# A change to a kernel

A Trainium2 kernel in raw Bass. Each change is traced through the code before it is run; then its result is given, and at the end why.

## The inputs

From the reference program:

~~~python
D_MODEL = 2048
BATCH = 1
SEQ = 128
DEPTH = 1
DEC_BATCH = 1
DEC_SEQ = 256
PAST_LEN = 128
GRID_W = 64
D_MIX = D_MODEL
D_A = D_MIX // 2
D_B = D_MIX - D_A
HEAD_A = 64
H_A = D_A // HEAD_A
CHUNK = 128
H_B = 8
HEAD_B = D_B // H_B
LORA_W = 64
LORA_A = 64
N_SHIFT = 4 * D_A + 2 * LORA_W + 2 * LORA_A
P_IN = N_SHIFT + 2 * D_B
PK_HEADS = 8
D_KEY = 256
HALF_KEY = D_KEY // 2
N_KEYS = 128
N_EXPERTS = N_KEYS * N_KEYS
TOPK = 16
TOKEN_BLOCK = 128
EPS = 1e-6
GN_EPS = 64e-5
kernel_name = "hybrid_rwkv7_chunkgmlp_peer_diffusion_step"
F32 = jnp.float32
_drawn_inputs = setup_inputs
def setup_inputs(seed: int = 0) -> dict:
    key = jax.random.key(seed)
    ks = jax.random.split(key, 40)
    nrm = lambda i, shape, s: jax.random.normal(ks[i], shape, F32) * s
    D = D_MODEL
    return {
        'x_prompt': nrm(0, (BATCH, SEQ, D), 1.0),
        'x_sample': nrm(1, (DEC_BATCH, DEC_SEQ, D), 1.0),
        'c': nrm(2, (DEC_BATCH, D), 1.0),
        'state_fwd': nrm(3, (DEC_BATCH, DEPTH, H_A, HEAD_A, HEAD_A), 0.5),
        'state_bwd': nrm(4, (DEC_BATCH, DEPTH, H_A, HEAD_A, HEAD_A), 0.5),
        'c_ctx': nrm(5, (D,), 1.0),
        'w_ada': nrm(6, (DEPTH, D, 6 * D), 0.5 * D ** -0.5),
        'b_ada': nrm(7, (DEPTH, 6 * D), 0.02),
        'g_pre1': 1.0 + nrm(8, (DEPTH, D), 0.02),
        'g_post1': 1.0 + nrm(9, (DEPTH, D), 0.02),
        'g_pre2': 1.0 + nrm(10, (DEPTH, D), 0.02),
        'g_post2': 1.0 + nrm(11, (DEPTH, D), 0.02),
        'w_in': nrm(12, (DEPTH, D, P_IN), D ** -0.5),
        'mu_shift': jax.random.uniform(ks[13], (DEPTH, N_SHIFT), F32),
        'w0': nrm(14, (DEPTH, 2, D_A), 0.5),
        'w2': nrm(15, (DEPTH, 2, LORA_W, D_A), 0.1),
        'a0': nrm(16, (DEPTH, 2, D_A), 0.3),
        'a2': nrm(17, (DEPTH, 2, LORA_A, D_A), 0.5 * LORA_A ** -0.5),
        'k_k': 0.85 + nrm(18, (DEPTH, D_A), 0.05),
        'k_a': 1.0 + nrm(19, (DEPTH, D_A), 0.05),
        'r_k': nrm(20, (DEPTH, H_A, HEAD_A), 0.1),
        'ln_x_w': 1.0 + nrm(21, (DEPTH, D_A), 0.02),
        'ln_x_b': nrm(22, (DEPTH, D_A), 0.02),
        'ln_v_w': 1.0 + nrm(23, (DEPTH, D_B), 0.02),
        'ln_v_b': nrm(24, (DEPTH, D_B), 0.02),
        'w_s': nrm(25, (DEPTH, H_B, CHUNK, CHUNK), CHUNK ** -0.5),
        'b_s': 1.0 + nrm(26, (DEPTH, H_B, CHUNK), 0.02),
        'w_out': nrm(27, (DEPTH, D_MIX, D), D_MIX ** -0.5),
        'w_query': nrm(28, (DEPTH, D, PK_HEADS * D_KEY), D ** -0.5),
        'sub_keys': nrm(29, (DEPTH, 2, PK_HEADS, N_KEYS, HALF_KEY), HALF_KEY ** -0.5),
        'expert_u': nrm(30, (DEPTH, N_EXPERTS, D), D ** -0.5),
        'expert_v': nrm(31, (DEPTH, N_EXPERTS, D), D ** -0.5),
    }
def setup_inputs(seed=0):
    import zlib
    import numpy as np
    out = dict(_drawn_inputs(seed))
    spreads = {}
    factors = {'state_fwd': 4.32,
     'state_bwd': 3.625,
     'g_post2': 8.0,
     'ln_x_w': 3.137,
     'ln_x_b': 3.403,
     'ln_v_w': 3.161,
     'ln_v_b': 3.412,
     'b_s': 3.206}
    for name, (base, spread) in spreads.items():
        noise = np.random.default_rng([zlib.crc32(name.encode()), seed]).standard_normal(out[name].shape)
        drawn = base * np.exp(spread * noise) if base else spread * noise
        out[name] = jnp.asarray(drawn.astype(out[name].dtype))
    for name, factor in factors.items():
        out[name] = (out[name] * factor).astype(out[name].dtype)
    return out
~~~

## The kernel

This version passes the check below. Parts that the changes do not touch are left out, as marked.

~~~python
from contextlib import ExitStack
import numpy as np
import concourse.bass as bass
from concourse import mybir
F32 = mybir.dt.float32
F32R = mybir.dt.float32r
U32 = mybir.dt.uint32
I32 = mybir.dt.int32
ALU = mybir.AluOpType
ACT = mybir.ActivationFunctionType
AX = mybir.AxisListType
P = 128
D = 2048
KD = D // P
CTX, LAT = 128, 256
T = CTX + LAT
# ... lines 17 to 22 left out
PAIRS = DA // P
# ... lines 24 to 27 left out
TOPK = 16
NK = 128
SLOTS = PKH * TOPK
# ... lines 31 to 72 left out
    def __init__(self, sem, start=0):
        self.sem, self.v = sem, start
class Chain:
    def __init__(self, eng, tally, it=None, per=0):
        self.eng, self.t, self.it, self.per, self.n = eng, tally, it, per, 0
    def at(self, n):
# ... lines 79 to 84 left out
    def wait(self, n=None):
        self.eng.wait_ge(self.t.sem, self.at(self.n if n is None else n))
# ... lines 87 to 100 left out
    def wait(self, eng, it, n):
        assert 1 <= n <= self.per, (n, self.per)
        eng.wait_ge(self.t.sem, it * self.per + self.t.v + n)
# ... lines 104 to 107 left out
def build_program(nc, x_t, c_t, cols_in, tables_in, spread_in, w_ada, w_in, w2a2, w_s, b_s, state_t, w_out, w_query,
                  keys_t, expert_u, expert_v, u_rows, y_out, state_out):
    ctx = ExitStack()
    def sem(name, start=0):
# ... lines 112 to 114 left out
    with ctx:
        ps = ctx.enter_context(nc.psum_tensor("ps", [P, 8, 512], F32))
# ... lines 117 to 119 left out
        mod = sb(ctx, "mod", [P, 96, 2])
# ... lines 121 to 123 left out
        def table(name):
            n = TABLE_NAMES.index(name)
            return tab[:, n, :] if n < NTAB else scan_tab[:, n - NTAB, :]
# ... lines 127 to 151 left out
        class Stream:
# ... lines 153 to 160 left out
            def first(self, sp, weights):
# ... lines 162 to 170 left out
            def high(self, act, it, n):
# ... lines 172 to 176 left out
                nc.scalar.activation(self.parts[n % len(self.parts)][0], self.raw[u], ACT.Copy).then_inc(hi_ready.sem, 1)
# ... lines 178 to 203 left out
            def two_drains(self, eng, parts, split, drains):
                first, both = parts[0] // RING, (parts[0] + parts[1]) // RING
                for start, end, drain in ((0, first, drains[0]), (first, both - 1, drains[1])):
# ... lines 207 to 228 left out
        ADA_FRONT = 32
        ada_used, ada_out, ada_turned = sem("ada_used"), sem("ada_out"), sem("ada_turned")
        ctx_modulated = sem("ctx_modulated")
        def ada_block(pe, c, w, bank, at, first=True, last=True):
            for k in range(KD):
                group = slice(32 * (k % 4), 32 * (k % 4) + 32)
                done = pe.matmul(ps[group, bank, at:at + P], c[:, k, :], w[:, k, :],
                                 start=(first and k < 4), stop=(last and k >= KD - 4))
            done.then_inc(ada_used.sem, 1)
# ... lines 238 to 250 left out
        class Modulate:
# ... lines 252 to 255 left out
            def vector(self, dve):
# ... lines 257 to 261 left out
                def context(k):
                    dve.wait_ge(dve_to_act.sem, dve_to_act.v + k + 1)
                    nc.vector.tensor_scalar(dst[:, k, 0:CTX], dst[:, k, 0:CTX], mod[:, self.scale_at + k, 0:1],
                                            mod[:, self.shift_at + k, 0:1], ALU.mult, ALU.add).then_inc(ctx_modulated.sem, 1)
# ... lines 266 to 274 left out
            def scalar(self, act):
                dst = self.dst
                ch = Chain(act, act_chain)
                for k in range(KD):
# ... lines 279 to 283 left out
                    nc.scalar.activation(hhi[:, k, :], dst[:, k, :], ACT.Copy).then_inc(act_to_dve.sem, 1)
# ... lines 285 to 289 left out
        with ExitStack() as s_scope, nc.Block() as block:
# ... lines 291 to 308 left out
            NADA = 6
# ... lines 310 to 312 left out
            at = NADA * KD * P
# ... lines 314 to 319 left out
            def _(sp):
# ... lines 321 to 323 left out
                for n in range(ADA_FRONT):
# ... lines 325 to 328 left out
                    if n >= NADA:
                        sp.wait_ge(ada_used.sem, n - NADA + 1)
# ... lines 331 to 338 left out
            def _(pe):
                pe.sem_inc(product_ready.sem, CREDIT)
                def turn(n):
                    block = FRONT_ORDER[n]
                    pe.wait_ge(ada_out.sem, n + 1)
                    pe.matmul(ps[:, SUM_BANK[part_of[n // 2]], 2 * block:2 * block + 2], ada_rows[:, n % 2, :],
                              table("pick")[:, 0:2], start=True, stop=True).then_inc(ada_turned.sem, 1)
# ... lines 346 to 358 left out
                for n in range(ADA_FRONT):
                    pe.wait_ge(ada_in[n % NADA].sem, 16 * (n // NADA + 1))
                    if n >= 2:
                        pe.wait_ge(ada_out.sem, n - 1)
# ... lines 363 to 384 left out
            def _(act):
# ... lines 386 to 394 left out
                def modulate(k):
# ... lines 396 to 401 left out
                    nc.scalar.activation(hhi[:, k, :], hf[:, k, :], ACT.Copy).then_inc(act_to_dve.sem, 1)
                for n in range(ADA_FRONT):
                    act.wait_ge(ada_used.sem, n + 1)
                    if n >= 2:
                        act.wait_ge(ada_turned.sem, n - 1)
                    nc.scalar.activation(ada_rows[:, n % 2, :], ps[:, 2 + n % 2, 0:P], ACT.Copy).then_inc(ada_out.sem, 1)
# ... lines 408 to 419 left out
                def drain_shift(it, u):
# ... lines 421 to 426 left out
                    nc.scalar.activation(grid[:, u, 1:GRID_H + 1, 1:GRID_W + 1],
                                         ps[:, u, CTX:T].rearrange("p (h w) -> p h w", w=GRID_W),
                                         ACT.Copy).then_inc(bank_free.sem, 1)
# ... lines 430 to 435 left out
            def _(dve):
# ... lines 437 to 455 left out
                def finish(part):
                    a, end = part_of.index(part), PART_ENDS[part]
                    size = end - a
                    dve.wait_ge(ada_turned.sem, 2 * end)
                    for first in (a, KD + a):
                        m = mod[:, first:first + size, :]
                        ch.done(nc.vector.tensor_tensor(
                            m, ps[:, SUM_BANK[part], 2 * first:2 * (first + size)].rearrange("p (j s) -> p j s", s=2),
                            col("b_ada", first, size).rearrange("p (j o) -> p j o", o=1).to_broadcast([P, size, 2]), ALU.add))
# ... lines 465 to 474 left out
                for k in range(KD):
                    first = part_of.index(part_of[k])
                    if k == first:
                        finish(part_of[k])
                    dve.wait_ge(dve_to_act.sem, dve_to_act.v + k + 1)
                    nc.vector.tensor_scalar(hf[:, k, 0:CTX], hf[:, k, 0:CTX], mod[:, KD + k, 0:1],
                                            mod[:, k, 0:1], ALU.mult, ALU.add).then_inc(ctx_modulated.sem, 1)
                    if k >= first + 2:
                        low(k - 2)
                    if k + 1 == PART_ENDS[part_of[k]]:
                        for i in range(max(first, k - 1), k + 1):
# ... lines 486 to 510 left out
            for r in range(NADA):
                ada_in[r].v = 16 * len(range(r, ADA_FRONT, NADA))
# ... lines 513 to 516 left out
        ada_buf = [x[:, :, :].rearrange("p k t -> p (k t)")[:, r * KD * P:(r + 1) * KD * P].rearrange("p (k c) -> p k c", k=KD)
                   for r in range(3)]
        mod_landed = raw_landed[RING:RING + 3]
        c32_ready, ada_kept = sem("c32_ready"), sem("ada_kept")
# ... lines 521 to 538 left out
        gates_in, gates = signal("gates_in", 4), signal("gates", 4)
# ... lines 540 to 543 left out
        def zb(first, it):
            return z[:, bass.ds(it + first, 1), :].rearrange("p o t -> p (o t)")
        def colr(name, it, more=0):
            return cols[:, bass.ds(it + (COLS[name][0] + more), 1)]
        def front_sums(pe, it, n, banks=(6, 7)):
            if n == 0:
                pe.wait_ge(lora_landed.sem, it * 16 + 16)
            if n >= 2:
                gates.wait(pe, it, n - 1)
            r = slice(64 * (n // 2), 64 * (n // 2) + 64)
            gates_in.inc(pe.matmul(ps[:, banks[n % 2], 0:T], lora[r, n % 2, :], z[r, (Z_LW, Z_LA)[n % 2], :], start=True, stop=True))
        def front_gates(act, it, d, banks=(6, 7)):
            gates_in.wait(act, it, 2 * d + 1)
            gates.inc(nc.scalar.activation(sg[d][:, :], ps[:, banks[0], 0:T], ACT.Sigmoid, bias=colr("w0", it, PAIRS * d)))
            gates_in.wait(act, it, 2 * d + 2)
            gates.inc(nc.scalar.activation(aa[d][:, :], ps[:, banks[1], 0:T], ACT.Sigmoid, bias=colr("a0", it, PAIRS * d)))
# ... lines 560 to 566 left out
        def front_step(dve, it, n):
            d = n // 4 if n < 8 else (n - 8) // 5
            fc = Chain(dve, front_chain, it, FRONT)
            if n < 8:
                k = n % 4
                fc.n = 7 * d + (0, 3, 4, 7)[k]
                if k == 0:
                    gates.wait(dve, it, 2 * d + 1)
                    if d:
                        fc.wait(7)
                    for i in range(TILES):
                        c = slice(i * P, (i + 1) * P)
                        fc.done(nc.vector.tensor_tensor_scan(cum[:, c], table("ones"), sg[d][:, c], 0.0, ALU.mult, ALU.add))
# ... lines 580 to 590 left out
            else:
                k = (n - 8) % 5
                fc.n = 14 + 3 * d + k
                if k == 0:
                    gates.wait(dve, it, 2 * d + 2)
# ... lines 596 to 609 left out
        with ExitStack() as c_scope, nc.Block() as block:
# ... lines 611 to 625 left out
            def _(sp):
# ... lines 627 to 630 left out
                for r in range(3):
                    sp.dma_start(ada_buf[r], w_ada[ADA_FRONT + r]).then_inc(mod_landed[r].sem, 16)
            @block.tensor
            def _(pe):
                for j in range(HB):
                    last = pe.matmul(ps[:, 0, 0:T], table("mean_db"), vz[:, j, :], start=(j == 0), stop=(j == HB - 1))
                last.then_inc(pe_to_dve.sem, 1)
                for j in range(PAIRS):
                    pe.wait_ge(squared.sem, j + 1)
                    last = pe.matmul(ps[0:16, 6, 0:T], table("heads16")[:, 16 * j:16 * j + 16], norm[:, j, :],
                                     start=(j == 0), stop=(j == PAIRS - 1))
                last.then_inc(squares_sum.sem, 1)
                for j in range(HB):
                    pe.wait_ge(act_to_pe.sem, act_to_pe.v + j // 2 + 1)
                    last = pe.matmul(ps[:, 1, 0:T], table("mean_db"), wide[:, j, :], start=(j == 0), stop=(j == HB - 1))
                last.then_inc(pe_to_act.sem, 1)
                pe.wait_ge(loads.sem, loads.v + 48)
                def turn(j):
# ... lines 649 to 652 left out
                    for c in range(TILES):
                        last = pe.transpose(ps[:, 2 + u, c * P:(c + 1) * P], vn[:, u, c * P:(c + 1) * P], table("ident"))
# ... lines 655 to 686 left out
            def _(act):
# ... lines 688 to 703 left out
                def copy(j):
# ... lines 705 to 707 left out
                    nc.scalar.activation(vt[:, j % RING, :], ps[:, 2 + j % RING, 0:T], ACT.Copy).then_inc(vt_ready.sem, 1)
# ... lines 709 to 773 left out
        with ExitStack() as d_scope, nc.Block() as block:
            def buf(name, shape):
                return sb(d_scope, name, shape)
            GR = 4
# ... lines 778 to 783 left out
            G = buf("G", [P, GR, TILES, 4, P])
            free = wide[:, :, :].rearrange("p b t -> p (b t)").rearrange("p (n g a t) -> p n g a t", n=2, g=GR, a=TILES)
            tn = free[:, 0]
            spare = wide[:, :, :].rearrange("p b t -> p (b t)")[:, GR * TILES * P:].rearrange("p (d a s t) -> p d a s t", d=2, a=TILES, s=2)
            kr_of = [[buf(f"kr{d}", [P, TILES, 2, P]) for d in range(2)], [spare[:, d] for d in range(2)]]
            xl = z[:, Z_VG:Z_VG + HB, :].rearrange("p b t -> p (b t)").rearrange("p (n g a t) -> p n g a t", n=2, g=GR, a=TILES)
            tt = buf("tt", [P, GR, TILES, P])
# ... lines 791 to 794 left out
            sa_ = [buf(f"sa{d}", [P, TILES, 2, HEAD]) for d in range(2)]
            s0 = [buf(f"s0_{d}", [P, 2, P]) for d in range(2)]
# ... lines 797 to 803 stand in the diff
            NL = len(LEVELS)
            y_copied, state_stored = sem("y_copied"), sem("state_stored")
# ... lines 806 to 811 left out
            xl_reset = sem("xl_reset")
            turned, tn_ready = signal("tn_turned", GR), signal("tn_ready", GR)
            xs_, xm = signal("x_products", NL * GR), signal("x_masked", NL * GR)
            tps, tadds = signal("t_products", (NL - 1) * GR), signal("t_added", (NL - 1) * GR)
            tt_products, tt_ready = signal("tt_products", NL * GR), signal("tt_ready", NL * GR)
# ... lines 817 to 823 left out
            every = [v_copied, gates_in, gates, centred, factors, multiplied, halves, operands, bonus_in,
                     bonus_sum, bonus_used, scores, scores_masked, init_ready, init_ready_dve, turned, tn_ready, xs_, xm, tps, tadds, tt_products,
                     tt_ready, toks, toks_ready, starts, rhs_in, rhs_ready, solved, solved_ready, state_sum,
# ... lines 827 to 833 stand in the diff
                return t.rearrange("p (a n s b) -> p a n s b", n=HEAD // b, s=2, b=b)[:, :, :, 1 - g // 2, :]
            def whole(t, g):
# ... lines 836 to 839 left out
            def _(sp):
# ... lines 841 to 843 left out
                def load_ada(j):
                    if j < PER_PAIR * PAIRS:
                        sp.wait_ge(ada_used.sem, ADA_FRONT + j - 2)
                        sp.dma_start(ada_buf[j % 3], w_ada[ADA_FRONT + j]).then_inc(mod_landed[j % 3].sem, 16)
                def one(it, front):
# ... lines 849 to 853 left out
                    for j in range(3, PER_PAIR + 2):
                        load_ada(PER_PAIR * it + j)
# ... lines 856 to 858 left out
                    load_ada(PER_PAIR * it + PER_PAIR + 2)
# ... lines 860 to 865 left out
            def _(pool):
                nc.gpsimd.memset(c48[:, :, :], 0.0).then_inc(c32_ready.sem, 1)
                pool.wait_ge(c32_ready.sem, 1)
                nc.gpsimd.tensor_copy(c48[:, :, 16:18], csil[:, :, :]).then_inc(c32_ready.sem, 1)
                eye = tab[:, TABLE_NAMES.index("ident"):TABLE_NAMES.index("ident") + 1, :].to_broadcast([P, GR * TILES, P])
                for n in range(2):
                    nc.gpsimd.tensor_copy(xl[:, n].rearrange("p g a t -> p (g a) t"), eye).then_inc(xl_reset.sem, GR)
                for it in range(PAIRS):
                    v_copied.inc(nc.gpsimd.tensor_copy(vs[:, :], zb(Z_V, it)))
                    ch = Chain(pool, pool_chain, it, 2)
                    for g in range(2):
# ... lines 877 to 879 left out
                        e = tab[:, TABLE_NAMES.index("ident"):TABLE_NAMES.index("ident") + 1, :].to_broadcast([P, TILES, P])
                        ch.link(nc.gpsimd.tensor_tensor(tt[:, g], G[:, g, :, 0, :], m, ALU.mult))
                        init_ready.inc(nc.gpsimd.tensor_tensor(tt[:, g], tt[:, g], e, ALU.add))
                    for lv, b in enumerate(LEVELS):
                        for g in range(GR):
                            tt_products.wait(pool, it, lv * GR + g + 1)
                            nc.gpsimd.tensor_copy(early(whole(xl[:, lv % 2], g), g, b),
                                                  early(table("ident"), g, b).to_broadcast([P, TILES, HEAD // b, b])
                                                  ).then_inc(xl_reset.sem, 1)
                    bonus_used.wait(pool, it, 1)
                    nc.gpsimd.tensor_scalar(zb(Z_K, it), zb(Z_K, it), colr("ln_x_b", it), None, ALU.add)
# ... lines 891 to 904 stand in the diff
                        toks.wait(act, it, 2 + d)
                        toks_ready.inc(nc.scalar.activation(btok[d][:, :, :, :].rearrange("p a b c -> p (a b c)"),
                                                            ps[:, 1 + d, :], ACT.Copy))
                def keep_values(it):
# ... lines 909 to 916 stand in the diff
                        halves.wait(act, it, 2)
# ... lines 918 to 925 stand in the diff
                            if n == 0:
                                front_gates(act, it + 1, 1)
# ... lines 928 to 930 left out
                    for turn, w in ((0, 2), (2, 1)):
                        n = 0 if turn == 0 else 1
                        for d in range(2):
# ... lines 934 to 940 stand in the diff
                                                                  ps[:, 2 + d, 0:P * w].rearrange("p (a h v) -> p a h v", a=w, h=2), ACT.Copy))
                    if not more:
# ... lines 943 to 946 left out
                    nc.scalar.activation(zb(Z_R, it), ps[:, 5, 0:T], ACT.Copy).then_inc(y_copied.sem, 1)
# ... lines 948 to 956 left out
            def _(dve):
# ... lines 958 to 975 left out
                def one(it, more, behind):
# ... lines 977 to 985 left out
                    for g in (2, 3):
                        scores_masked.wait(dve, it, 9 + g)
                        ch.link(nc.vector.tensor_tensor(tt[:, g], G[:, g, :, 0, :], scan_tables("two1").to_broadcast([P, TILES, P]), ALU.mult))
                        init_ready_dve.inc(nc.vector.tensor_tensor(
                            tt[:, g], tt[:, g], table("ident").rearrange("p (o t) -> p o t", o=1).to_broadcast([P, TILES, P]), ALU.add))
                    def state_starts():
                        dve.wait_ge(state_landed.sem, it * 16 + 16)
                        halves.wait(dve, it, 2)
                        for d in range(2):
                            f, l = TURN[d][1], TURN[d][2]
                            starts.inc(nc.vector.scalar_tensor_tensor(
                                out=s0[d][:, 0, :].rearrange("p (h v) -> p h v", h=2), in0=s_in[:, d:d + 1, :].to_broadcast([P, 2, HEAD]),
                                scalar=half[d][:, f:f + 1], in1=table("head_sum").rearrange("p (h v) -> p h v", h=2),
# ... lines 999 to 1003 left out
                    for lv, b in enumerate(LEVELS):
                        for g in range(GR):
                            xs_.wait(dve, it, lv * GR + g + 1)
                            dve.wait_ge(xl_reset.sem, it * (NL * GR) + lv * GR + g + 1)
                            mask = scan_tables(f"half{g // 2}_{b}")[:, 0, :]
                            xm.inc(nc.vector.tensor_tensor(
                                early(whole(xl[:, lv % 2], g), g, b), dense(ps[:, g % 2, 0:TILES * HEAD], b),
                                early(mask, g, b).to_broadcast([P, TILES, HEAD // b, b]), ALU.mult))
                        if lv == NL - 1:
                            break
                        for g in range(GR):
                            n = lv * GR + g
# ... lines 1016 to 1025 left out
                    for d in range(2):
# ... lines 1027 to 1033 left out
                        starts.inc(nc.vector.scalar_tensor_tensor(out=s0[d][:, 1, :], in0=stm[d][:, :], scalar=half2[d][:, 0:1],
                                                                  in1=table("head_sum"), op0=ALU.mult, op1=ALU.mult))
# ... lines 1036 to 1042 left out
                dve_chain.v += 9 * PAIRS
            @block.tensor
# ... lines 1045 to 1060 stand in the diff
                    for i in range(TILES):
                        last = pe.transpose(ps[:, 0, i * P:(i + 1) * P], vs[:, i * P:(i + 1) * P], table("ident"))
                    toks.inc(last)
                def turn_factors(it, d):
                    multiplied.wait(pe, it, 2 * d + 2)
                    for j in range(2):
                        c = slice(TURN[d][j] * P, (TURN[d][j] + 1) * P)
                        pe.transpose(ps[:, 1 + d, 2 * j * P:(2 * j + 1) * P], bq[d][:, c], table("ident"))
                        last = pe.transpose(ps[:, 1 + d, (2 * j + 1) * P:(2 * j + 2) * P], kq[d][:, c], table("ident"))
                    toks.inc(last)
                def one(it, more):
                    kr = kr_of[it % 2]
                    gates.wait(pe, it, 4)
                    for n in range(2 * TILES):
                        d, tile = n // TILES, n % TILES
                        c = slice(tile * P, (tile + 1) * P)
                        if tile == 0:
                            operands.wait(pe, it, d + 1)
# ... lines 1079 to 1084 stand in the diff
                                m = kr[d][heads[hh], tile, :, :].rearrange("p a t -> p (a t)")
                                last = pe.matmul(ps[:, 4 + 2 * ((n + 1) % 2) + hh, b * 2 * P:(b + 1) * 2 * P], src[d][heads[hh], c], m,
# ... lines 1087 to 1089 left out
                    def turn_first(g):
# ... lines 1091 to 1093 left out
                            init_ready_dve.wait(pe, it, g - 1)
                        for i in range(TILES):
# ... lines 1096 to 1101 stand in the diff
                    if more:
                        front_sums(pe, it + 1, 0)
                        front_sums(pe, it + 1, 1)
                    last_y = [None]
                    def y_of(tile):
                        if tile:
                            for d in range(2):
                                pe.matmul(ps[:, 5, tile * P:(tile + 1) * P], s0[d][:, TURN[d].index(tile) - 1, :], kr[d][:, tile, 1, :],
                                          start=(d == 0), stop=False)
                        out = [ps[heads[hh], 5, tile * P:(tile + 1) * P] for hh in range(2)]
                        for d in range(2):
                            turn = TURN[d].index(tile)
# ... lines 1114 to 1119 left out
                    def x_product(lv, g):
                        b = LEVELS[lv]
                        if lv * GR + g >= 2:
                            xm.wait(pe, it, lv * GR + g - 1)
                        if lv == 0:
# ... lines 1125 to 1127 left out
                                last = pe.matmul(ps[rows_, g % 2, i * HEAD:(i + 1) * HEAD].rearrange("p (n b) -> p n b", b=b),
                                                 G[:, g, i, 0, rows_], early(tn[:, g, i], g, b)[:, 0], start=True, stop=True)
# ... lines 1130 to 1135 stand in the diff
                    x_product(0, 2)
                    x_product(0, 3)
                    if more:
                        front_sums(pe, it + 1, 2)
                        front_sums(pe, it + 1, 3)
# ... lines 1141 to 1148 stand in the diff
                            if lv < NL - 1:
                                if m >= 2:
                                    tadds.wait(pe, it, m - 1)
                                for i in range(TILES):
                                    for rows_ in heads:
                                        last = pe.matmul(ps[rows_, 2 + g % 2, i * HEAD:(i + 1) * HEAD].rearrange("p (n b) -> p n b", b=b),
                                                         tt[:, g, i, rows_], early(xl[:, lv % 2, g, i], g, b)[:, 0], start=True, stop=True)
# ... lines 1156 to 1158 left out
                            for i in range(TILES):
                                for rows_ in heads:
                                    last = pe.matmul(ps[rows_, 4 + g % 2, i * HEAD:(i + 1) * HEAD].rearrange("p (n b) -> p n b", b=b),
                                                     xl[:, lv % 2, g, i, rows_], late(tt[:, g, i], g, b)[:, 0], start=True, stop=True)
                            tt_products.inc(last)
# ... lines 1164 to 1171 stand in the diff
                            if more:
# ... lines 1173 to 1179 stand in the diff
                        for d in range(2):
                            starts.wait(pe, it, 2 * n + d + 1)
# ... lines 1182 to 1193 left out
                        tt_ready.wait(pe, it, NL * GR)
                        for d in range(2):
                            rhs_ready.wait(pe, it, 2 * n + d + 1)
                            for j in range(w):
                                for hh in range(2):
                                    for rows_ in heads:
                                        last = pe.matmul(ps[rows_, 2 + d, (2 * j + hh) * HEAD:(2 * j + hh + 1) * HEAD],
                                                         tt[:, 2 * d + hh, TURN[d][turn + j], rows_], rs[d][:, j, hh, :],
# ... lines 1202 to 1208 stand in the diff
                                    tile = TURN[d][j]
                                    out = ps[:, 6 + d, j * P:(j + 1) * P]
# ... lines 1211 to 1236 left out
        def add_to_residual(branch, squares):
# ... lines 1238 to 1241 left out
            with nc.Block() as block:
# ... lines 1243 to 1268 left out
                def _(pe):
                    for k in range(KD):
                        pe.wait_ge(act_to_pe.sem, act_to_pe.v + 1 + k)
                        last = pe.matmul(ps[:, 7, 0:T], table("mean_d"), squares[:, k, :], start=(k == 0), stop=(k == KD - 1))
# ... lines 1273 to 1287 left out
        def query_high(act, n):
            act.wait_ge(w_landed[n].sem, 16)
            nc.scalar.activation(whi[:, n], raw[:, n], ACT.Copy).then_inc(w_high.sem, 1)
# ... lines 1291 to 1295 left out
        with ExitStack() as n_scope, nc.Block() as block:
# ... lines 1297 to 1306 left out
            def _(sp):
                sp.dma_start(spread[:, :], spread_in).then_inc(loads.sem, 16)
                st.first(sp, w_out)
# ... lines 1310 to 1317 left out
            def _(pe):
                for j in range(PAIRS):
                    pe.matmul(ps[:, j, 0:T], table("head_mean"), z[:, j, :], start=True, stop=True).then_inc(gn_mean.sem, 1)
                for j in range(PAIRS):
                    pe.wait_ge(squared.sem, squared.v + j + 1)
                    last = pe.matmul(ps[0:16, 0, 0:T], table("heads16")[:, 16 * j:16 * j + 16], z[:, Z_V + j, :],
# ... lines 1324 to 1347 left out
                pe.matmul(ps[:, 7, 0:T], table("mean_d"), square_sum, start=True, stop=False)
                pe.wait_ge(squared_out.sem, squared_out.v + KD)
                pe.matmul(ps[:, 7, 0:T], table("mean_d"), z[:, Z_U + KD - 1, :], start=False, stop=True).then_inc(pe_to_act.sem, 1)
# ... lines 1351 to 1356 left out
            def _(act):
# ... lines 1358 to 1363 left out
                nc.scalar.activation(hhi[:, PAIRS:KD, :], z[:, Z_U:Z_U + HB, :], ACT.Copy).then_inc(y_high.sem, 1)
                for n in range(RING):
                    st.high(act, 0, n)
                for j in range(PAIRS):
                    act.wait_ge(y_ready.sem, j + 1)
                    nc.scalar.activation(hhi[:, j, :], z[:, j, :], ACT.Copy).then_inc(y_high.sem, 1)
# ... lines 1370 to 1374 left out
                def gated_out(it, u):
                    o = flat(z[:, bass.ds(it * RING + u + OUT_AT, 1), :])
                    nc.scalar.activation(o[:, 0:CTX], ps[:, u, 0:CTX], ACT.Copy,
                                         scale=mod[:, bass.ds(it * RING + u + 32, 1), 0:1].rearrange("p o s -> p (o s)"))
                    nc.scalar.activation(o[:, CTX:T], ps[:, u, CTX:T], ACT.Copy,
                                         scale=mod[:, bass.ds(it * RING + u + 32, 1), 1:2].rearrange("p o s -> p (o s)")
# ... lines 1381 to 1395 left out
            def _(dve):
# ... lines 1397 to 1423 left out
                for j in range(PAIRS - 3, PAIRS):
                    low(j)
# ... lines 1426 to 1432 stand in the diff
                def add_square(it, u):
                    dve.wait_ge(squared_out.sem, it * RING + squared_out.v + u + 1)
# ... lines 1435 to 1470 left out
        assert EARLY_DOTS + sum(SCAT_DOTS) + REST == SLOTS and EARLY_DOTS <= TOPK
        TURN_OF = 12
        TURNS = (REST - 4) // TURN_OF
        assert REST == TURNS * TURN_OF + 4 and M_SCAT % 2 == 0 and M_REST % 2 == 0
# ... lines 1475 to 1479 left out
        gates = sb(ctx, "gates", [P, TILES, SLOTS])
        halves_at = sb(ctx, "halves_at", [P, 2 * TILES * SLOTS])
        first, second = [halves_at[:, n * TILES * SLOTS:(n + 1) * TILES * SLOTS].rearrange("p (t s) -> p t s", t=TILES) for n in range(2)]
        slot = halves_at[:, 0:3 * LAT].rearrange("p (a t) -> p a t", a=3)
# ... lines 1484 to 1490 left out
        def carve(frees, *shape):
# ... lines 1492 to 1494 left out
            assert frees[0] <= 16384
# ... lines 1496 to 1568 left out
        def high_of(act, m):
            act.wait_ge(w_landed[raw_at(m)].sem, landings(m))
            act.wait_ge(prod.sem, m - 1)
            nc.scalar.activation(whi[:, m % 2], u_raw[raw_at(m)], ACT.Copy).then_inc(w_high.sem, 1)
        def up_product(pe, r, bank):
            for k in range(KD):
                moving_hi, moving_lo = hhi[:, k, CTX:T], hlo[:, k, CTX:T]
                pe.matmul(bank, whi[:, r, k, :], moving_hi, start=(k == 0), stop=False)
                pe.matmul(bank, whi[:, r, k, :], moving_lo, start=False, stop=False)
                last = pe.matmul(bank, wlo[:, r, k, :], moving_hi, start=False, stop=(k == KD - 1))
# ... lines 1579 to 1582 left out
        with nc.Block() as block:
            @block.sync
            def _(sp):
# ... lines 1586 to 1636 left out
                def groups(r, at):
                    sp.dma_start(gate_in[:, r].rearrange("p e t -> p (e t)"),
                                 gate_table[:, bass.ds(at, 2), :].rearrange("p e t -> p (e t)")).then_inc(gate_landed[r].sem, 16)
                    sp.dma_start(act_in[:, r].rearrange("p e t -> p (e t)"),
                                 act_table[:, bass.ds(at, 2), :].rearrange("p e t -> p (e t)")).then_inc(gate_landed[r].sem, 16)
# ... lines 1642 to 1661 left out
            def _(act):
# ... lines 1663 to 1668 left out
                for h in range(PKH):
                    m = h * PER_HEAD
                    for n in range(2):
                        act.wait_ge(prod.sem, m + n + 1)
                        nc.scalar.activation(qs[:, n, :], ps[:, n, 0:T], ACT.Copy).then_inc(q_out.sem, 1)
                        high_of(act, m + n + 2)
                    if h == 0:
                        for j in range(4):
                            act.wait_ge(ht_turned.sem, j + 1)
                            nc.scalar.activation(htok[:, j * 512:(j + 1) * 512], ps[:, (6, 3)[j % 2], :], ACT.Copy
# ... lines 1679 to 1681 left out
                    for n in range(2):
# ... lines 1683 to 1685 left out
                        nc.scalar.activation(score[:, n, :, :].rearrange("p t k -> p (t k)"), ps[:, 4 + n, 0:T], ACT.Copy
# ... lines 1687 to 1689 left out
                def gate_quad(q):
                    act.wait_ge(fa_mask.sem, q + 1)
                    for t in range(4):
                        f = fa[:, (4 * q) % 8 + t, :]
                        nc.scalar.activation(f, f, ACT.Copy, scale=slot[:, 0, 4 * q + t:4 * q + t + 1]).then_inc(fa_act.sem, 1)
                def copies(q):
# ... lines 1696 to 1699 left out
                    nc.scalar.activation(stage[:, s % 2, :, t0:t0 + 4],
                                         ps[:, (0, 1, 4, 5)[q % 4], :].rearrange("p (t i) -> p i t", t=4),
                                         ACT.Copy).then_inc(staged.sem, 1)
# ... lines 1703 to 1705 left out
                for n in range(UPRE):
                    gelu(M_PRE + n, U_PRE + n)
                    high_of(act, M_PRE + n + 2)
                    if n == UPRE - 4:
                        act.wait_ge(chosen.sem, 1)
                        nc.scalar.activation(gates[:, :, :], gates[:, :, :], ACT.Exp).then_inc(gates_exp.sem, 1)
                    if n == UPRE - 2:
                        act.wait_ge(slots_turned.sem, 1)
                        nc.scalar.activation(slot[:, :, :], ps[:, 4:7, 0:LAT], ACT.Copy).then_inc(slots_here.sem, 1)
# ... lines 1715 to 1730 left out
                def rest(it, n):
# ... lines 1732 to 1741 left out
                    nc.scalar.activation(whi[:, r], source, ACT.Copy).then_inc(w_high.sem, 1)
# ... lines 1743 to 1749 left out
                nc.scalar.activation(act_hi[:, 0], act_in[:, 0], ACT.Copy).then_inc(act_high.sem, 1)
                act.wait_ge(ug_used.sem, SLOTS)
                nc.scalar.activation(dots[:, :], dots[:, :], ACT.Gelu_apprx_tanh).then_inc(weights_in.sem, 1)
                def period(it, j, more=True):
                    if more:
# ... lines 1755 to 1757 left out
                        nc.scalar.activation(act_hi[:, (j + 1) % 2], act_in[:, (j + 1) % 2], ACT.Copy).then_inc(act_high.sem, 1)
                        for e in range(2):
# ... lines 1760 to 1762 left out
                            nc.scalar.activation(whi[:, e], v_raw[r], ACT.Copy).then_inc(w_high.sem, 1)
# ... lines 1764 to 1784 left out
                nc.scalar.activation(accs[:, :], accs[:, :], ACT.Copy, scale=tok_sum[:, 0:1]).then_inc(evicted.sem, 1)
            @block.tensor
            def _(pe):
                def first_queries():
                    for k in range(KD):
                        pe.wait_ge(dve_to_pe.sem, dve_to_pe.v + k + 1)
                        for r in range(2):
                            if k == 0:
                                pe.wait_ge(w_low[r].sem, 1)
                            bank = ps[:, r, 0:T]
# ... lines 1795 to 1799 left out
                def query(m, i):
# ... lines 1801 to 1803 left out
                    bank = ps[:, u, 0:T]
# ... lines 1805 to 1855 left out
                def table_quad(q):
                    bank = (0, 1, 4, 5)[q % 4]
# ... lines 1858 to 1880 left out
                def down(it, b, first=False, last=False):
# ... lines 1882 to 1886 left out
                    for tile in range(2):
                        ah, al = [t[:, b // 2, r, tile * P:(tile + 1) * P] for t in (act_hi, act_lo)]
                        for c in range(4):
                            bank, part = ps[:, 4 * tile + c, :], slice(c * 512, (c + 1) * 512)
# ... lines 1891 to 1948 left out
            def _(dve):
# ... lines 1950 to 1969 left out
                def choose(h, ch):
# ... lines 1971 to 1982 left out
                    at = slice(h * TOPK, (h + 1) * TOPK)
# ... lines 1984 to 2098 left out
                nc.vector.tensor_tensor(dots[:, :], dots[:, :], gates[:, 0, :], ALU.mult).then_inc(weights_ready.sem, 1)
# ... lines 2100 to 2206 left out
~~~

## The check

Each version is built for the chip and then run in the instruction-level simulator with its race detector on. The run must end, and the outputs must be finite and agree with the reference within bounds. A version can fail by a data race, a semaphore race, a deadlock, NaN or inf, wrong values, a read of memory that it has not written, or a refusal by the build. The simulator fills memory that was never written with NaN and refuses most reads of bytes that still belong to an earlier tile.

## Change 1, to the kernel above

~~~diff
--- before.py
+++ after.py
@@ -797,7 +797,9 @@
             c48 = buf("c48", [P, KD, 48])
             ada_row = buf("ada_row", [P, P])
             PER_PAIR = (3 * KD * 2 - ADA_FRONT) // PAIRS
-            ADA_SLOTS = [(1, 0), (1, 2), (2, 0), (2, 2), (3, 0), (3, 2), (4, 0), (5, 0)]
+            ADA_EARLY, ADA_LEVELS = 5, (1, 2, 3)
+            ADA_LATE = len(ADA_LEVELS)
+            assert ADA_EARLY + ADA_LATE == PER_PAIR
             TURN = [(0, 1, 2), (0, 2, 1)]
             heads = [slice(0, HEAD), slice(HEAD, P)]
             LEVELS = (2, 4, 8, 16, 32, 64)
@@ -827,7 +829,7 @@
                      state_out_ready, y_sum]
             def tiled(t):
                 return t.rearrange("p (a t) -> p a t", a=TILES)
-            INIT_BANK = (3, 0, 2, 3)
+            INIT_BANK = (2, 0, 3, 2)
             def early(t, g, b):
                 return t.rearrange("p (a n s b) -> p a n s b", n=HEAD // b, s=2, b=b)[:, :, :, g // 2, :]
             def late(t, g, b):
@@ -891,14 +893,15 @@
                 ch.close(PAIRS)
             @block.scalar
             def _(act):
-                def ada_copy(it):
-                    act.wait_ge(ada_used.sem, ADA_FRONT + PER_PAIR * (it + 1))
-                    act.wait_ge(ada_turned.sem, ADA_FRONT + it)
-                    nc.scalar.activation(ada_row[:, :], ps[:, 7, 0:P], ACT.Copy).then_inc(ada_out.sem, 1)
-                def ada_sums(it):
-                    act.wait_ge(ada_turned.sem, ADA_FRONT + it + 1)
-                    a = ADA_FRONT + PER_PAIR * it
-                    nc.scalar.activation(mod[:, a:a + PER_PAIR, :], ps[:, 7, P:P + 2 * PER_PAIR].rearrange("p (j s) -> p j s", s=2),
+                def ada_copy(it, late):
+                    act.wait_ge(ada_used.sem, ADA_FRONT + PER_PAIR * it + (PER_PAIR if late else ADA_EARLY))
+                    act.wait_ge(ada_turned.sem, ADA_FRONT + 2 * it + late)
+                    nc.scalar.activation(ada_row[:, :], ps[:, 7 if late else 3, 0:P], ACT.Copy).then_inc(ada_out.sem, 1)
+                def ada_sums(it, late):
+                    act.wait_ge(ada_turned.sem, ADA_FRONT + 2 * it + late + 1)
+                    a, n, bank, at = ((ADA_FRONT + PER_PAIR * it + ADA_EARLY, ADA_LATE, 7, P) if late else
+                                      (ADA_FRONT + PER_PAIR * it, ADA_EARLY, 3, T))
+                    nc.scalar.activation(mod[:, a:a + n, :], ps[:, bank, at:at + 2 * n].rearrange("p (j s) -> p j s", s=2),
                                          ACT.Copy).then_inc(ada_kept.sem, 1)
                 def keep_factors(it):
                     for d in range(2):
@@ -909,8 +912,11 @@
                     toks.wait(act, it, 1)
                     toks_ready.inc(nc.scalar.activation(vtok[:, :], ps[:, 0, 0:T], ACT.Copy))
                 def one(it, more):
+                    ada_copy(it, 0)
                     for g in range(GR):
                         turned.wait(act, it, g + 1)
+                        if g == 2:
+                            ada_sums(it, 0)
                         tn_ready.inc(nc.scalar.activation(tn[:, g], tiled(ps[:, INIT_BANK[g], 0:T]), ACT.Copy))
                     if more:
                         operands.wait(act, it, 2)
@@ -918,8 +924,8 @@
                         front_gates(act, it + 1, 0)
                     for n in range(NL * GR):
                         g, b = n % GR, LEVELS[n // GR]
-                        if (n // GR, g) == ADA_SLOTS[-1]:
-                            ada_copy(it)
+                        if (n // GR, g) == (ADA_LEVELS[-1] + 1, 0):
+                            ada_copy(it, 1)
                         tt_products.wait(act, it, n + 1)
                         tt_ready.inc(nc.scalar.activation(late(whole(tt, g), g, b), dense(ps[:, 4 + g % 2, 0:TILES * HEAD], b), ACT.Copy))
                         if more:
@@ -934,7 +940,7 @@
                             rhs_in.wait(act, it, 2 * n + d + 1)
                             rhs_ready.inc(nc.scalar.activation(rs[d][:, 0:w], ps[:, 0 + d, 0:P * w].rearrange("p (a h v) -> p a h v", a=w, h=2), ACT.Copy))
                         if turn == 0:
-                            ada_sums(it)
+                            ada_sums(it, 1)
                         for d in range(2):
                             solved.wait(act, it, 2 * n + d + 1)
                             solved_ready.inc(nc.scalar.activation(sa_[d][:, turn:turn + w],
@@ -1045,16 +1051,20 @@
             def _(pe):
                 def ada(it, slot):
                     j = PER_PAIR * it + slot
-                    if slot == 0:
+                    if j == 0:
                         pe.wait_ge(c32_ready.sem, 2)
-                        if it < PAIRS - 1:
-                            gates.wait(pe, it + 1, 4)
+                    late = slot >= ADA_EARLY
+                    n = slot - ADA_EARLY if late else slot
+                    if slot == ADA_EARLY and it < PAIRS - 1:
+                        gates.wait(pe, it + 1, 4)
                     pe.wait_ge(mod_landed[j % 3].sem, mod_landed[j % 3].v + 16 * (j // 3 + 1))
-                    at = 16 - 2 * slot
-                    ada_block(pe, c48[:, :, at:at + 32], ada_buf[j % 3], 7, 0, first=(slot == 0), last=(slot == PER_PAIR - 1))
-                def ada_turn(it):
-                    pe.wait_ge(ada_out.sem, ADA_FRONT + it + 1)
-                    pe.matmul(ps[:, 7, P:P + 2 * PER_PAIR], ada_row[:, :], table("pick")[:, 0:2 * PER_PAIR], start=True, stop=True
+                    at = 16 - 2 * n
+                    ada_block(pe, c48[:, :, at:at + 32], ada_buf[j % 3], 7 if late else 3, 0,
+                              first=(n == 0), last=(slot in (ADA_EARLY - 1, PER_PAIR - 1)))
+                def ada_turn(it, late):
+                    pe.wait_ge(ada_out.sem, ADA_FRONT + 2 * it + late + 1)
+                    bank, at, n = (7, P, 2 * ADA_LATE) if late else (3, T, 2 * ADA_EARLY)
+                    pe.matmul(ps[:, bank, at:at + n], ada_row[:, :], table("pick")[:, 0:n], start=True, stop=True
                               ).then_inc(ada_turned.sem, 1)
                 def turn_values(it):
                     v_copied.wait(pe, it, 1)
@@ -1079,6 +1089,7 @@
                         if n == 1:
                             pe.wait_ge(y_copied.sem, it + 1)
                         if n >= 2:
+                            ada(it, n - 2)
                             scores_masked.wait(pe, it, 2 * n - 2)
                         for b, src in enumerate((bq, kq)):
                             for hh in range(2):
@@ -1096,6 +1107,7 @@
                             last = pe.transpose(ps[:, INIT_BANK[g], i * P:(i + 1) * P], tt[:, g, i], table("ident"))
                         turned.inc(last)
                     toks_ready.wait(pe, it, 3)
+                    ada(it, 4)
                     turn_first(0)
                     turn_first(1)
                     scores_masked.wait(pe, it, 12)
@@ -1130,6 +1142,7 @@
                         xs_.inc(last)
                     x_product(0, 0)
                     x_product(0, 1)
+                    ada_turn(it, 0)
                     turn_first(2)
                     tn_ready.wait(pe, it, 1)
                     turn_first(3)
@@ -1141,8 +1154,6 @@
                     for lv, b in enumerate(LEVELS):
                         for g in range(GR):
                             m = lv * GR + g
-                            if g == 2 and (lv, g) in ADA_SLOTS:
-                                ada(it, ADA_SLOTS.index((lv, g)))
                             xm.wait(pe, it, m + 1)
                             if lv > 0:
                                 tt_ready.wait(pe, it, m - GR + 1)
@@ -1164,8 +1175,8 @@
                         if lv == NL - 1:
                             break
                         for g in range(GR):
-                            if g == 2:
-                                ada(it, ADA_SLOTS.index((lv + 1, 0)))
+                            if g == 2 and lv + 1 in ADA_LEVELS:
+                                ada(it, ADA_EARLY + ADA_LEVELS.index(lv + 1))
                             tadds.wait(pe, it, lv * GR + g + 1)
                             x_product(lv + 1, g)
                         if lv == 0:
@@ -1173,7 +1184,7 @@
                                 gates.wait(pe, it + 1, 4)
                             bonus_in.wait(pe, it, 1)
                             bonus_sum.inc(pe.matmul(ps[:, 6, 0:T], table("head_sum"), bon[:, :], start=True, stop=True))
-                    ada_turn(it)
+                    ada_turn(it, 1)
                     bonus_used.wait(pe, it, 1)
                     for turn, w in ((0, 2), (2, 1)):
                         n = 0 if turn == 0 else 1
@@ -1202,7 +1213,6 @@
                                                          start=True, stop=True)
                             solved.inc(last)
                         if turn == 0:
-                            pe.wait_ge(ada_kept.sem, it + 1)
                             for d in range(2):
                                 solved_ready.wait(pe, it, d + 1)
                                 for j in range(2):
@@ -1426,7 +1436,7 @@
                 dve.wait_ge(y_split.sem, PAIRS + 1)
                 nc.vector.memset(square_sum, 0.0).then_inc(sq_added.sem, 1)
                 ch = Chain(dve, dve_chain)
-                dve.wait_ge(ada_kept.sem, PAIRS)
+                dve.wait_ge(ada_kept.sem, 2 * PAIRS)
                 finish_modulation(ch, ADA_FRONT, 96, mod[:, ADA_FRONT:96, :])
                 dve.sem_inc(out_gates.sem, 1)
                 ch.close()
~~~

### Trace

1. The hunks, in order.
 - Constants: `ADA_SLOTS` gives way to `ADA_EARLY = 5` and `ADA_LEVELS = (1, 2, 3)`; `5 + 3 == PER_PAIR`.
 - `INIT_BANK`: `(3, 0, 2, 3)` becomes `(2, 0, 3, 2)`.
 - Scalar: `ada_copy` and `ada_sums` gain `late`. The early half uses bank 3 (columns 0:128 and 384:394), the late half bank 7 (0:128 and 128:134).
 - Scalar `one`: early copy first, early sums at `g == 2`, late copy at level 4, late sums at turn 0.
 - Tensor `ada` and `ada_turn`: split in the same way, and the `gates` wait moves to slot 5.
 - Tensor `one`: slots 0 to 3 at `n` = 2 to 5, slot 4 after `toks_ready`, early turn before `turn_first(2)`. Slots 5 to 7 go between levels, and the `ada_kept` wait is removed.
 - Vector, later block: `ada_kept` is awaited at `2 * PAIRS`.

2. Counts. `PAIRS` = 1024/128 = 8 and `PER_PAIR` = (96-32)/8 = 8. Each pair gives two increments each to `ada_out`, `ada_turned` and `ada_kept`. At it=0 the early copy waits `ada_used` 37 and `ada_turned` 32, the early turn waits `ada_out` 33, and the early sums wait `ada_turned` 33. The late copy waits 40 and 33, the late turn 34, the late sums 34. At it=7 the copies wait `ada_used` 93 and 96, and the last sum waits `ada_turned` 48. `ada_kept` ends at 16, which equals `2 * PAIRS`. Every step lines up.

3. Values. `c48` holds `csil` at columns 16:18 and zeros elsewhere. With `at = 16 - 2 * n`, slot n lands in rows 2n and 2n+1 of each 32-row group, n = 0..4 early and 0..2 late. `pick[:, 0:10]` and `[:, 0:6]` select those rows, a prefix of the old 16-column selection. `mod` gets 32+8it..+5, then +5..+8, so all 64 blocks are covered. `j == 0` alone waits for `c32_ready` 2; later slots follow it in the same queue.

4. Accumulation in bank 3. `start` is true only at n=0 for k<4, one per 32-partition group. PSUM (the Trainium skill's "PSUM — Partial Sum Buffer") clears written bits over the whole bank for each quadrant written, so any other `start` in bank 3 between slots 0 and 4 would spoil the sum. Scores write `4 + 2*((n+1)%2) + hh`, banks 4 to 7. Values use bank 0 and factors 1 and 2. The printed lines put nothing else in bank 3. Slot 4 stops the group before the turn starts another.

5. Is bank 3 free when slot 0 begins? Its last use in pair it-1 is `ps[:, 2 + d]` at d=1, read by the scalar `solved_ready` copy. The tensor engine waits `y_copied` at `it + 1` at n=1, before `ada(it, 0)` at n=2. The scalar engine issues the y copy after the solve copies, and the skill gives that queue as strict FIFO. The increment of the later copy therefore covers the earlier read. At it=0 the preceding Block ends first.

6. Early copy and turn against writers of bank 3. After slot 4 come `turn_first(0)` (bank 2), `turn_first(1)` (bank 0), and x products in banks 0 and 1. `ada_turn(it, 0)` waits for `ada_out`, so the copy has read 0:128. `turn_first(2)` then writes bank 3 columns 0:384. Does it destroy the sums at 384:394? It clears bits, not data, and those columns are not written. Could the scalar read collide with the transposes? `turned.wait(act, it, 3)` stands in front of `ada_sums(it, 0)`, so they have completed. The next bank 3 write is the level 0 t-product for g=1. The x products for g=2 and g=3 come before it; their `lv == 0` waits are among left-out lines. `xm.wait(pe, it, m + 1)` at m=2 comes only after that write, so it is not the guard. Tiles `tn[:, 2]` and `tn[:, 3]` are read by those x products, so their waits must cover `tn_ready` 3 and 4. Both copies follow the sums on the scalar queue, so the sums are covered as well.

7. New `INIT_BANK` assignments. Bank 2 for g=0: its factor transposes are read by `toks_ready` 3, awaited just before. Bank 2 for g=3: `tn_ready.wait(pe, it, 1)` covers the g=0 copy. Bank 0 for g=1 is unchanged.

8. Does the scalar engine block itself by placing `ada_copy(it, 0)` first in `one`? It needs slot 4, which needs `toks_ready` 3. The old first wait, `turned` 1, also lay behind `toks_ready.wait(pe, it, 3)` and all six scores, so the token copies already precede this point. Closed apart from the weight loads.

9. Loads. Block j waits `ada_used` at 32+j-2, meaning block j-3 is consumed. For it=0, blocks 0..2 are preloaded and block 3 waits for 33, after slot 0. Slot 4's block waits for 34, after slot 1. For it=1, slots 0..2 need blocks 8, 9, 10. Block 10 is issued at the tail of pair 0, behind left-out lines of `sp`, and blocks 11 and 12 behind the left-out head of pair 1. These slots are now needed earlier, at the scores. Whether those lines wait for something that comes after the scores of the next pair is not shown. Nothing printed makes such a cycle.

10. Late half. Slot 5 runs in level 0's x loop at g=2 and waits `gates` 4 of it+1. `front_gates(act, it + 1, 1)` runs at scalar n=0, after t-product 1, which is already issued. So no cycle arises, and the front sums are out of bank 7. Slots 6 and 7 fall at the ends of levels 1 and 2. The scalar late copy at n=16 waits for slot 7, issued before any level 3 product. On the last pair, bank 7's scores are cleared by `scores_masked` 12.

11. `ada_row` is a single buffer. The late copy waits for the early turn (32+2it+1), and the next early copy waits for the late turn (32+2(it+1)). Both overwrites are ordered.

12. Removed `ada_kept` wait. It kept d=1 products in `ps[:, 6 + d]` (bank 7) off the late sums' read. The scalar order is `rhs_ready` copies, `ada_sums(it, 1)`, `solved_ready` copies; the tensor engine still waits `solved_ready` d+1 before those products. In-order completion covers the read. The kernel relies on the same rule in `gated_out`, where only the second copy increments.

13. Names: `late` is rebound only as a parameter or a local of `ada`, so the slicing helper `late(...)` in `one` stays intact. Column 394 fits the 512-column bank, and scalar reads of fp32 PSUM are legal.

14. Weighing: counts, values and bank lifetimes close. The riskiest new access is the early sums' read of bank 3 beside `turn_first(2)`, closed by `turned.wait(act, it, g + 1)` at g=2. The residual doubt is a load cycle through the unseen `sp` lines. The forecast is a pass.

Verdict before the run: it passes the check (chance of passing: 83 in 100).

### Result

The version passed the check. It also gave the right result on a Trainium2 chip.

## Why change 1 passed

A near version failed with a data race:

~~~text
PsumBankConflict: PSUM bank conflict (core 0): DVE READ(ps) and the earlier PE WRITE(ps) both use PSUM bank 0, partitions 0-31, and nothing orders them: the earlier instruction is PE instruction #3180 and engine DVE is only synchronized with PE instructions through #3173.
Prior Instruction I-5476 :  PE Matmult wait:S[ada_out]>=33 out=[dt.float32@ps_set+384:[[4096, 128], [1, 10]]] in=[dt.float32@tab_set+384:[[512, 128], [1, 10]], dt.float32@ada_row_set:[[128, 128], [1, 128]]] start_tensor_calc=True stop_tensor_calc=True tile_size=(128, 128) tile_position=(0, 0)  update:S[ada_turned]++1
[cut]
~~~

From that version to this one (the hunks that bear on the fault; 2 others are left out):

~~~diff
--- before.py
+++ after.py
@@ -898,8 +898,9 @@
                     act.wait_ge(ada_turned.sem, ADA_FRONT + 2 * it + late)
                     nc.scalar.activation(ada_row[:, :], ps[:, 7 if late else 3, 0:P], ACT.Copy).then_inc(ada_out.sem, 1)
-                def ada_sums(it):
-                    act.wait_ge(ada_turned.sem, ADA_FRONT + 2 * (it + 1))
-                    a = ADA_FRONT + PER_PAIR * it
-                    nc.scalar.activation(mod[:, a:a + PER_PAIR, :], ps[:, 0, T:T + 2 * PER_PAIR].rearrange("p (j s) -> p j s", s=2),
+                def ada_sums(it, late):
+                    act.wait_ge(ada_turned.sem, ADA_FRONT + 2 * it + late + 1)
+                    a, n, bank, at = ((ADA_FRONT + PER_PAIR * it + ADA_EARLY, ADA_LATE, 7, P) if late else
+                                      (ADA_FRONT + PER_PAIR * it, ADA_EARLY, 3, T))
+                    nc.scalar.activation(mod[:, a:a + n, :], ps[:, bank, at:at + 2 * n].rearrange("p (j s) -> p j s", s=2),
                                          ACT.Copy).then_inc(ada_kept.sem, 1)
                 def keep_factors(it):
@@ -915,4 +916,6 @@
                     for g in range(GR):
                         turned.wait(act, it, g + 1)
+                        if g == 2:
+                            ada_sums(it, 0)
                         tn_ready.inc(nc.scalar.activation(tn[:, g], tiled(ps[:, INIT_BANK[g], 0:T]), ACT.Copy))
                     if more:
@@ -1061,8 +1064,6 @@
                 def ada_turn(it, late):
                     pe.wait_ge(ada_out.sem, ADA_FRONT + 2 * it + late + 1)
-                    if it:
-                        pe.wait_ge(ada_kept.sem, it)
-                    at, n = (T + 2 * ADA_EARLY, 2 * ADA_LATE) if late else (T, 2 * ADA_EARLY)
-                    pe.matmul(ps[:, 0, at:at + n], ada_row[:, :], table("pick")[:, 0:n], start=True, stop=True
+                    bank, at, n = (7, P, 2 * ADA_LATE) if late else (3, T, 2 * ADA_EARLY)
+                    pe.matmul(ps[:, bank, at:at + n], ada_row[:, :], table("pick")[:, 0:n], start=True, stop=True
                               ).then_inc(ada_turned.sem, 1)
                 def turn_values(it):
~~~

The place most likely to break is where the sums from `ada_turn` land in PSUM. Here the early turn writes bank 3, columns 384:394, after `pe.wait_ge(ada_out.sem, ADA_FRONT + 2 * it + late + 1)`, and the scalar engine reads them behind `turned.wait(act, it, g + 1)` at `g == 2`. Vector works in banks 0 and 1 at that point, through `ps[:, g % 2, 0:TILES * HEAD]`, so it does not meet the early turn there.

The near version wrote `ps[:, 0, at:at + n]`. Its message shows the PE matmul with `wait:S[ada_out]>=33` and a ten-column output at `ps_set+384`: the early turn of pair 0, placed just after x products 0 and 1. Vector was synchronized with PE only through #3173, while the turn was #3180. The vector reader is likely the level 0 masking of product 0 in bank 0: it waits for that product, and the turn comes later on the PE queue. Different columns do not help, because the PSUM page and the message both apply the rule by bank and quadrant.

The changed line `bank, at, n = (7, P, 2 * ADA_LATE) if late else (3, T, 2 * ADA_EARLY)` removes that meeting. The late sums sit in bank 7, read before the `solved_ready` copies that PE awaits.

The trace in hindsight. The forecast was right. Step 6 decided it: bank 3 for the early turn, with the scalar read ordered by `turned` 3. It did not say why bank 0 would fail, though it placed the x products in banks 0 and 1. Step 12 closes the removed `ada_kept` wait through the scalar queue order, and the simulator accepts it. One statement in step 10 is false as written: slot 7 is issued at `g == 2` of the x loop of level 2, after `x_product(3, 0)` and `x_product(3, 1)`, so it does not precede every level 3 product. It does precede the level 3 products that feed `tt_products`, so the conclusion about the late copy stands. Steps 6 and 9 rested on left-out lines: the `lv == 0` waits and the weight loads on `sp`. Step 5 also needs a first increment of `y_copied` that no printed line gives. The passing run settles the load-cycle doubt of step 9, since the run ended, and the chip run gave the right result.

To carry over. When a small matmul result is moved into a PSUM bank or issued earlier, list every engine that may still be reading that bank and quadrant at that point, disjoint columns included, and find the wait on the writer that covers each one.
